# A change to a kernel

A Trainium2 kernel in raw Bass for eight cores. Each change is traced through the code before it is run; then its result is given, and at the end why.

## The inputs

From the reference program:

~~~python
D_MODEL = 2048
BATCH = 2
SEQ = 4096
DEPTH = 1
HEAD_DIM = 128
HEADS_PER_GROUP = 8
DILATED_GROUPS = ((128, 1), (512, 4), (2048, 16))
N_ATTN_GROUPS = len(DILATED_GROUPS)
ATTN_QKV = N_ATTN_GROUPS * HEADS_PER_GROUP * HEAD_DIM
ATTN_OUT = HEADS_PER_GROUP * HEAD_DIM
BLK = 128
ROPE_THETA = 500000.0
ROT_DIM = HEAD_DIM // 4
POOL_SIZES = (2, 4, 8, 16)
POOL_WIDTH = D_MODEL // 2
POOL_GROUP = POOL_WIDTH // len(POOL_SIZES)
IN_COLS = 3 * ATTN_QKV + ATTN_OUT + 2 * POOL_WIDTH + 2 * D_MODEL
NORM_EPS = 1e-6
kernel_name = "hybrid_dilated_attn_pool_gated_merge"
def setup_inputs(seed: int = 0) -> dict:
    key = jax.random.key(seed)
    ks = jax.random.split(key, 12)
    f = jnp.float32
    x = jax.random.normal(ks[0], (BATCH, SEQ, D_MODEL), f)
    norm_gain = 1.0 + 0.02 * jax.random.normal(ks[1], (D_MODEL,), f)
    w_in = jax.random.normal(ks[2], (D_MODEL, IN_COLS), f) * D_MODEL ** -0.5
    b_gates = 0.02 * jax.random.normal(ks[3], (2 * D_MODEL,), f)
    q_norm_gain = 1.0 + 0.02 * jax.random.normal(ks[4], (HEAD_DIM,), f)
    k_norm_gain = 1.0 + 0.02 * jax.random.normal(ks[5], (HEAD_DIM,), f)
    pool_maps = jax.random.normal(ks[6], (len(POOL_SIZES), POOL_GROUP, POOL_GROUP), f) * POOL_GROUP ** -0.5
    pool_scale = 1.0 + 0.1 * jax.random.normal(ks[7], (POOL_WIDTH,), f)
    w_branch_attn = jax.random.normal(ks[8], (ATTN_OUT, D_MODEL), f) * ATTN_OUT ** -0.5
    w_branch_pool = jax.random.normal(ks[9], (POOL_WIDTH, D_MODEL), f) * POOL_WIDTH ** -0.5
    w_out = jax.random.normal(ks[10], (D_MODEL, D_MODEL), f) * D_MODEL ** -0.5
    return {"x": x, "norm_gain": norm_gain, "w_in": w_in, "b_gates": b_gates,
            "q_norm_gain": q_norm_gain, "k_norm_gain": k_norm_gain,
            "pool_maps": pool_maps, "pool_scale": pool_scale,
            "w_branch_attn": w_branch_attn, "w_branch_pool": w_branch_pool, "w_out": w_out}
~~~

## The kernel

This version passes the check below. Parts that the changes do not touch are left out, as marked.

~~~python
import numpy as np
import concourse.bass as bass
import concourse.mybir as mybir
from concourse.bass_utils import run_bass_kernel_spmd
from contextlib import ExitStack
F32 = mybir.dt.float32
BF16 = mybir.dt.bfloat16
AF = mybir.ActivationFunctionType
ALU = mybir.AluOpType
D = 2048
KC = 16
TOWN = 1024
THALO = 2048
NTOK = TOWN + THALO
SEQ = 4096
EPS = 1e-6
NHEAD = 8
SQ128 = float(np.sqrt(128.0))
PRE = 16
UW = PRE + TOWN
CQ, CK, CV, CZA, CU, CZP, CG = 0, 3072, 6144, 9216, 10240, 11264, 12288
C_QG, C_KG, C_PS, C_BG, C_IC = 0, 1, 2, 10, 42
NCST = 42 + 64
M_A, M_B, M_C = 0, 512, 1024
NMSK = 1536
T_G = (0, 1152, 2688)
NTAB = 1152 + 1536 + 3072
SEQ_G = ((1, 2, 0), (2, 1, 0), (1, 2, 0), (2, 1, 0))
UNITS = [(g, 2 * hp + i, n == 0, n == 2) for hp in range(4) for n, g in enumerate(SEQ_G[hp]) for i in range(2)]
TILES = [("o", i) for i in range(9)] + [("h", i) for i in (14, 13, 12)] + [("h", i) for i in range(12)]
U_PARTS = ((0, 347), (347, 347), (694, 346))
NV = (9, 12, 24)
def qk_parts(g, kind):
    own = [("o", 0, 512), ("o", 512, 512)]
    if kind == "q":
        return own
    return {0: [("h", 1920, 128)], 1: [("h", 1536, 512)], 2: [("h", 512 * m, 512) for m in range(4)]}[g] + own
def rope_cuts(g, kind):
    if kind == "q":
        return [(0, 1024)]
    return {0: [(0, 640), (640, 1152)], 1: [(0, 768), (768, 1536)], 2: [(0, 1024), (1024, 2048), (2048, 3072)]}[g]
GATES = {1: 0, 2: 2, 3: 3}
START = [
# ... lines 44 to 55 left out
SMALL = {
# ... lines 57 to 71 left out
def cut_needs(g, kind, c):
    if kind == "q":
        return 1
    return {0: (1, 2), 1: (2, 2), 2: (3, 3, 5)}[g][c]
def order():
    steps = []
    def project(key, between=None):
        for part in range(4):
            steps.append(("mm", key, part))
            steps.extend((between or {}).get(part + 1, ()))
    def front(j):
        return [("sq", j), ("sc", j)]
    def spelled(s):
        if s[0] == "t":
            return [("turn",) + s[1:], ("ev",) + s[1:]]
        return front(s[1]) if s[0] == "f" else [("map",) + s[1:]]
# ... lines 88 to 105 left out
        for blk in (2 * gq, 2 * gq + 1):
# ... lines 107 to 128 left out
    at = {}
    def put(i, quarter, *what):
        at.setdefault((i, quarter), []).extend(what)
# ... lines 132 to 135 left out
    for i, key in enumerate(row):
        put(i, 4, ("end", key))
        if key[0] == "qk":
            u, kind, c = key[1:]
            short = row[i + 1][0] == "qk" and UNITS[row[i + 1][1]][0] == 0 and row[i + 1][2:] == ("k", 0)
            put(i + 1, 4 if short else 2, ("nrm", key))
            g = UNITS[u][0]
            cuts = [n for n in range(len(rope_cuts(g, kind))) if cut_needs(g, kind, n) == c]
            for n in cuts:
                rope = (u, kind, n)
                if g == 2 and kind == "k":
                    put(i + (1, 1, 1)[n], (2, 2, 4)[n], ("rope0",) + rope)
                    put(i + (3, 3, 3)[n], (1, 4, 1)[n], ("rope1",) + rope)
                elif kind == "k":
                    put(i + 1, 4 if short else 2, ("rope0",) + rope)
                    put(i + (2, 3)[n], (4, 1)[n], ("rope1",) + rope)
                else:
                    put(i + 1, 3, ("rope0",) + rope)
                    put(i + 2, 3, ("rope1",) + rope)
# ... lines 155 to 168 left out
    for i, key in enumerate(row):
# ... lines 170 to 184 left out
    def load(src, row, *keys, slot=None):
        if slot is None:
            slot, ctr[0] = ctr[0] % 4, ctr[0] + 1
        loads.append((src, row, slot, keys[-1]))
        for k in keys:
            of.setdefault(k, len(loads) - 1)
    for blk in range(2):
# ... lines 192 to 195 left out
        for blk in (2 * gq, 2 * gq + 1):
# ... lines 197 to 211 left out
    def gate(db):
        for w in range(2):
            load("in", CG + w * D + 128 * db, ("g", db, w, 0), ("g", db, w, 1))
# ... lines 215 to 222 left out
    return loads, of
ZE = ((0, PRE, 512 - PRE), (1, PRE, 512), (0, 512, 512), (0, TOWN, PRE), (1, PRE + 512, 512))
RING = {"pp": 3, "psc": 2, "pnd": 2, "rr": 2, "sq": 2, "E": 3, "pt": 2, "rot": 2}
def taken(step):
    what = step[0]
    if what == "mm" and step[2] == 0:
        return [("psc" if step[1][0] == "ze" and step[1][1] > 2 else "pp", step[1])]
    if what == "end" and step[1][0] in ("zp", "za"):
        return [("rr", step[1])]
    if what == "end" and step[1][0] == "qk":
        return [("sq", step[1])]
    if what == "nrm":
        return [("rr", step[1])]
    if what == "map":
        return [("psc", step)] + ([("pt", step)] if step[2] == 0 else [])
    if what == "y":
        return [("pnd" if step[3] else "psc", step)]
    ring = {"gain": ("pp",), "turn": ("pnd",), "zfin": ("rr",), "s": ("psc", "E"), "p": ("pnd",), "rope0": ("rot",)}
    return [(r, step) for r in ring.get(what, ())]
def emptied(ring, key):
    what = key[0]
# ... lines 244 to 255 left out
        return {"zfin": ("v_zs", ("ze",) + key[1:]), "zp": ("v_pt", ("map",) + key[1:]), "qk": ("v_ks", key),
                "za": ("v_aT", key)}[what]
    if ring == "sq":
        return "ps", key
    if ring == "E":
        return "pv", ("p",) + key[1:]
    if ring == "pt":
        return "d_pt", key[:2]
    return "v_rope", ("rope1",) + key[1:]
def ring_slots(steps):
    slot, before, held = {}, {}, {r: [] for r in RING}
    for step in steps:
        for ring, key in taken(step):
            n = len(held[ring])
            held[ring].append(key)
            slot[ring, key] = n % RING[ring]
            before[ring, key] = held[ring][n - RING[ring]] if n >= RING[ring] else None
    return slot, before
class Counts:
    def __init__(self, known):
        self.known, self.noted, self.total = known, {}, {}
    def up(self, name, key, by):
        self.total[name] = self.total.get(name, 0) + by
        self.noted[name, key] = self.total[name]
        return by
    def on(self, name, key):
        return self.known[name, key] if self.known else 1
SIGNALS = (["pp", "tp", "ps", "sc", "pv", "y", "o"]
# ... lines 284 to 290 left out
def build_program(known=None):
    nc = bass.Bass("TRN2", target_bir_lowering=False)
    xh = nc.dram_tensor("xh", [NTOK, D], F32, kind="ExternalInput").ap()
    w_in = nc.dram_tensor("w_in", [128 * 128, KC * 128], F32, kind="ExternalInput").ap()
    w_y = nc.dram_tensor("w_y", [16 * 128, 16 * 128], F32, kind="ExternalInput").ap()
    w_out = nc.dram_tensor("w_out", [4 * 128, KC * 512], F32, kind="ExternalInput").ap()
    pmaps = nc.dram_tensor("pmaps", [128, 8 * 256], F32, kind="ExternalInput").ap()
    gain = nc.dram_tensor("gain", [1, D], F32, kind="ExternalInput").ap()
    cst_d = nc.dram_tensor("cst", [128, NCST], F32, kind="ExternalInput").ap()
    msk_d = nc.dram_tensor("msk", [128, NMSK], F32, kind="ExternalInput").ap()
    tab_d = nc.dram_tensor("tab", [64, NTAB], F32, kind="ExternalInput").ap()
    out_d = nc.dram_tensor("out", [TOWN, D], F32, kind="ExternalOutput").ap()
    pt_d = nc.dram_tensor("pt_spill", [128, 8 * TOWN], BF16, kind="Internal").ap()
    steps = order()
    loads, load_of = weight_loads()
    slot, before = ring_slots(steps)
    C = Counts(known)
    with ExitStack() as es:
# ... lines 309 to 311 left out
        def place(name, shape, dt, at=None):
            nbytes = int(np.prod(shape[1:])) * (4 if dt == F32 else 2)
            if at is None:
                at = top[0]
                top[0] += ((nbytes + 31) // 32) * 32
            assert at + nbytes <= limit, (name, at, nbytes, limit)
            return nc.alloc_sbuf_tensor_at("s_" + name, shape, dt, offset=at)
        class Zone:
            def __init__(self, at, size):
                self.at, self.end = at, at + size
            def put(self, name, shape, dt):
                t = place(name, shape, dt, at=self.at)
                self.at += ((int(np.prod(shape[1:])) * (4 if dt == F32 else 2) + 31) // 32) * 32
                assert self.at <= self.end, (name, self.at, self.end)
                return t
# ... lines 327 to 330 left out
        aT_at = top[0]
# ... lines 332 to 338 left out
        cst = place("cst", [128, NCST], F32)
        ones = place("ones", [128, 128], BF16)
        halfb = place("halfb", [128, 32], F32)
        sq_t = [place(f"sq{i}", [128, 512], BF16) for i in range(2)]
        rr_t = [place(f"rr{i}", [128, 512], F32) for i in range(2)]
        R_at = top[0]
        R_size = limit - R_at
# ... lines 346 to 362 left out
        zB = Zone(R_at, R_size)
# ... lines 364 to 367 left out
        E_t = [zB.put(f"E{i}", [128, 512], BF16) for i in range(3)]
        ND_t = [zB.put(f"ND{i}", [128, 2, TOWN], F32) for i in range(2)]
        zB.at = max(zB.at, R_at + 5 * 4 * D)
        vS1 = zB.put("vSb", [128, 12, 256], BF16)
        kS[0] = zB.put("kS0", [128, 3072], BF16)
        qS[0] = zB.put("qS0", [128, 1024], BF16)
        rot_t[1] = zB.put("rot1", [64, 1024], BF16)
        rot_t[0] = zB.put("rot0", [64, 1024], BF16)
        vS_t = [vS1, vS2]
        zC = Zone(R_at, R_size)
        mT = zC.put("mT", [128, KC, TOWN], BF16)
        wo = [zC.put("wo0", [128, KC, 512], BF16), None, None, None]
# ... lines 380 to 391 left out
        def psb(name):
            return es.enter_context(nc.psum_tensor("p_" + name, [128, 512], F32))
        pp_t = [psb(f"pp{i}") for i in range(3)]
        pS = psb("pS")
        psc_t = [psb(f"psc{i}") for i in range(2)]
        pnd_t = [psb(f"pnd{i}") for i in range(2)]
        tp_t = [p[:, :].bitcast(BF16) for p in pnd_t]
        bank = {"pp": pp_t, "psc": psc_t, "pnd": pnd_t}
        sem = {k: es.enter_context(nc.semaphore("s_" + k)) for k in SIGNALS}
        def on(name, key):
            return sem[name], C.on(name, key)
        def up(name, key, by=1):
            return sem[name], C.up(name, key, by)
        def free(ring, key):
            held = before[ring, key]
            return None if held is None else on(*emptied(ring, held))
        def held_in(key):
            ring = "psc" if key[0] == "ze" and key[1] > 2 else "pp"
            return bank[ring][slot[ring, key]]
        def columns(key):
            what = key[0]
            if what == "u":
                blk, p = key[1:]
                lo, n = U_PARTS[p] if blk > 1 else (128 * p - 128, 144 if p == 8 else 128)
                return "o", lo, n
            if what == "ze":
                return ("o",) + ZE[key[1]][1:]
            if what == "qk":
                side, lo, n = qk_parts(UNITS[key[1]][0], key[2])[key[3]]
                return side, lo + (PRE if side == "o" else 0), n
            return "o", PRE + 512 * key[-1], 512
# ... lines 423 to 436 left out
        def stored(u, kind, i):
            g = UNITS[u][0]
            t = kS[u % 2] if kind == "k" else qS[u % 2]
            side, lo, n = qk_parts(g, kind)[i]
            if g == 0:
                c0 = (lo - 1920 if side == "h" else 128 + lo) if kind == "k" else lo
                return t[:, c0:c0 + n], 1
            if g == 1:
                t4 = t[:, 0:1536 if kind == "k" else 1024].rearrange("p (r l) -> p r l", r=4)
                c0 = 128 * i
                return t4[:, :, c0:c0 + 128], 4
            if side == "h":
                return t[:, 0:2048].rearrange("p (r l) -> p r l", r=16)[:, :, lo // 16:lo // 16 + 32], 16
            own = t[:, 2048:3072] if kind == "k" else t[:, 0:1024]
            return own.rearrange("p (r l) -> p r l", r=8)[:, :, lo // 8:lo // 8 + 64], 8
        def spread(ap2, q):
            return ap2 if q == 1 else ap2.rearrange("p (l r) -> p r l", r=q)
        MASK = {"A": mskb[:, M_A:M_A + 512], "B": mskb[:, M_B:M_B + 512], "C": mskb[:, M_C:M_C + 512]}
        def batch(u, b):
            g, h = UNITS[u][0], UNITS[u][1]
            ks, qs = kS[u % 2], qS[u % 2]
            vs = vS_t[u // 2 % 2][:, :, 128 * (h % 2):128 * (h % 2) + 128]
            sc, pv = [], []
            if g == 0:
                for qq in range(2):
                    i, e0 = 2 * b + qq, qq * 256
                    q_ap = qs[:, 128 * i:128 * i + 128]
                    sc.append((ks[:, 128 * i:128 * i + 128], q_ap, e0, 128))
                    sc.append((ks[:, 128 * i + 128:128 * i + 256], q_ap, e0 + 128, 128))
                    pv.append((qq * 128, [(vs[:, i, :], e0, 0, 128), (vs[:, i + 1, :], e0 + 128, 0, 128)]))
                return sc, MASK["A" if b == 0 else "B"], pv
            if g == 1:
                ks3 = ks[:, 0:1536].rearrange("p (r l) -> p r l", r=4)
                qs3 = qs[:, 0:1024].rearrange("p (r l) -> p r l", r=4)
                for qq in range(2):
                    e0 = qq * 256
                    q_ap = qs3[:, b, 128 * qq:128 * qq + 128]
                    sc.append((ks3[:, b, 128 * qq:128 * qq + 128], q_ap, e0, 128))
                    sc.append((ks3[:, b, 128 * qq + 128:128 * qq + 256], q_ap, e0 + 128, 128))
                    pv.append((qq * 128, [(vs[:, 3 * b + qq, :], e0, 0, 128), (vs[:, 3 * b + qq + 1, :], e0 + 128, 0, 128)]))
                return sc, MASK["A"], pv
            ksh = ks[:, 0:2048].rearrange("p (r l) -> p r l", r=16)
            kso = ks[:, 2048:3072].rearrange("p (r l) -> p r l", r=8)
            qs3 = qs[:, 0:1024].rearrange("p (r l j) -> p r j l", r=8, j=2)
            for pq in range(2):
                pi, e0 = b + 4 * pq, pq * 256
                sc.append((ksh[:, pi, :], qs3[:, pi, 0, :], e0, 64))
                sc.append((ksh[:, pi + 8, :], qs3[:, pi, 1, :], e0 + 64, 64))
                sc.append((kso[:, pi, :], qs3[:, pi, :, :], e0 + 128, 128))
                pv.append((64 * pq, [(vs[:, 16 + pi, :], e0 + 128, None, 128), (vs[:, pi, :], e0, 0, 64),
                                     (vs[:, pi + 8, :], e0 + 64, 128, 64)]))
            return sc, MASK["C"], pv
        def sums(u, b, bank_ap):
            g, NDs = UNITS[u][0], ND_t[UNITS[u][1] % 2]
            if g == 0:
                return NDs[:, :, 256 * b:256 * b + 256], bank_ap.rearrange("p (w c) -> p w c", w=2)
            if g == 1:
                return (NDs[:].rearrange("p w (l r) -> p w r l", r=4)[:, :, b, :],
                        bank_ap.rearrange("p (w c) -> p w c", w=2))
            return (NDs[:].rearrange("p w (l s b) -> p w s b l", s=4, b=4)[:, :, :, b, :],
                    bank_ap.rearrange("p (w s l) -> p w s l", w=2, s=4))
        def rows_of(u, kind):
            return kS[u % 2] if kind == "k" else qS[u % 2]
        def rope_table(u, kind, c, row):
            g = UNITS[u][0]
            c0, c1 = rope_cuts(g, kind)[c]
            if g == 1 and kind == "q":
                return tab[row:row + 32, T_G[1]:T_G[2]].rearrange("p (r l) -> p r l", r=4)[:, :, 128:384]
            t0 = T_G[g] + c0 + (0 if kind == "k" else {0: 128, 2: 2048}[g])
            return tab[row:row + 32, t0:t0 + c1 - c0]
        def x_buffer(j):
            return j % 4 if j < 9 else (j - 8) % 3
        def pe_program(t):
            v_of = {}
            def quarter(key, part):
                what = key[0]
                ring = "psc" if what == "ze" and key[1] > 2 else "pp"
                P = held_in(key)
                _, _, ws, _ = loads[load_of[key]]
                if part == 0:
                    if free(ring, key):
                        t.wait_ge(*free(ring, key))
                    t.wait_ge(*on(f"d_w{ws}", load_of[key]))
                    if what == "v":
                        t.wait_ge(*on(f"d_w{ws + 1}", load_of[key] + 1))
                if what == "v":
# ... lines 523 to 525 left out
                    if part == 0 and pair == 0 and n == 0:
                        t.wait_ge(*on("a_tp", ("turn", 11, 0)))
                        t.wait_ge(*on("v_tp", ("turn", 11, 1)))
                        t.wait_ge(*on("a_h16", 0))
                    if part == 0 and pair == 0 and n == 1:
                        t.wait_ge(*on("a_tp", ("turn", 23, 0)))
                        t.wait_ge(*on("v_tp", ("turn", 23, 1)))
                    c = part // 2
                    if 2 * pair + c >= len(v_of[n]):
# ... lines 535 to 556 left out
            for step in steps:
# ... lines 558 to 581 left out
                elif what == "map":
# ... lines 583 to 590 left out
                    P = psc_t[slot["psc", step]]
                    for k2 in range(2):
                        ins = t.matmul(P[:], lhsT=pm[:, 2 * gq + k2, 128 * half:128 * half + 128],
                                       rhs=dT[:, 2 * gq + k2, 512 * m:512 * m + 512], start=k2 == 0, stop=k2 == 1)
                    ins.then_inc(*up("sc", step))
                elif what == "nrm":
                    key = step[1]
                    n = columns(key)[2]
                    t.wait_ge(*on("a_sq", key))
                    if nrm_before[key]:
                        t.wait_ge(*on("a_rr", ("ln", nrm_before[key])))
                    t.matmul(pS[:, 0:n], lhsT=ones[:], rhs=sq_t[slot["sq", key]][:, 0:n], start=True,
                             stop=True).then_inc(*up("ps", key))
                elif what == "s":
                    u, b = step[1:]
                    if free("psc", step):
                        t.wait_ge(*free("psc", step))
                    if b == 0:
                        t.wait_ge(*on("v_rope", ("rope1", u, "q", 0)))
                    P = psc_t[slot["psc", step]]
                    for k_ap, q_ap, e0, n in batch(u, b)[0]:
                        ins = t.matmul(P[:, e0:e0 + n], lhsT=k_ap, rhs=q_ap, start=True, stop=True)
                    ins.then_inc(*up("sc", step))
                elif what == "p":
                    u, b = step[1:]
                    t.wait_ge(*free("pnd", step))
                    t.wait_ge(*on("v_E", (u, b)))
                    if b == 0 and u % 2 == 0:
                        t.wait_ge(*on("a_v", ("v", u // 2, (NV[UNITS[u][0]] - 1) // 2)))
                    P = pnd_t[slot["pnd", step]]
                    E = E_t[slot["E", ("s", u, b)]]
                    for c0, jobs in batch(u, b)[2]:
                        for of_ones in range(2):
                            for ji, (v_ap, e0, oc, n) in enumerate(jobs):
                                if oc is None:
# ... lines 626 to 630 left out
                                ins = t.matmul(o_ap, lhsT=ones[:] if of_ones else v_ap, rhs=E[:, e0:e0 + n],
                                               start=ji == 0, stop=ji == len(jobs) - 1)
                    ins.then_inc(*up("pv", step))
                elif what == "y":
                    db, m, br = step[1:]
# ... lines 636 to 648 left out
                elif what == "o":
# ... lines 650 to 658 left out
                    P = (pp_t + [pS])[n % 4]
                    for db in range(KC):
                        if n == 0 and db == KC - 1:
                            t.wait_ge(*on("v_mT", KC - 1))
                        ins = t.matmul(P[:], lhsT=mT[:, db, 128 * tt:128 * tt + 128], rhs=wo[cg][:, db, :],
                                       start=db == 0, stop=db == KC - 1)
                    ins.then_inc(*up("o", n))
        normed = [s[1] for s in steps if s[0] == "nrm"]
        nrm_before = {k: (normed[i - 1] if i else None) for i, k in enumerate(normed)}
        def act_program(a):
            def silu(key, P, n, ready):
                R = rr_t[slot["rr", key]][:, 0:n]
                if free("rr", key):
                    a.wait_ge(*free("rr", key))
                a.wait_ge(*ready)
                a.activation(out=R, in_=P, func=AF.Exp, scale=-1.0).then_inc(*up("a_si", (key, 0)))
                a.wait_ge(*on("a_si", (key, 0)))
                a.activation(out=R, in_=R, func=AF.Ln, bias=1.0).then_inc(*up("a_si", (key, 1)))
                a.wait_ge(*on("a_si", (key, 1)))
                a.activation(out=R, in_=R, func=AF.Exp, scale=-1.0).then_inc(*up("a_si", (key, 2)))
            a.dma_start(out=grow[:], in_=gain).then_inc(*up("d_gr", 0, 16))
            a.wait_ge(*on("v_one", "ones"))
            a.activation(out=halfb[:, 0:1], in_=ones[:, 0:1], func=AF.Square).then_inc(*up("a_hb", 0))
            for step in steps:
# ... lines 683 to 729 left out
                elif what == "end" and step[1][0] == "v":
                    key = step[1]
                    n, pair = key[1:]
                    k = min(2, NV[UNITS[2 * n][0]] - 2 * pair)
                    a.wait_ge(*on("pp", key))
                    if n == 0 and pair == 0:
                        a.wait_ge(*on("v_dT", 7))
                    if n > 1 and pair == 0:
                        a.wait_ge(*on("pv", ("p", 2 * n - 3, 3)))
                    a.copy(out=vS_t[n % 2][:, 2 * pair:2 * pair + k, :],
                           in_=held_in(key)[:, 0:256 * k].rearrange("p (t c) -> p t c", c=256)).then_inc(*up("a_v", key))
                elif what == "end" and step[1][0] == "qk":
                    key = step[1]
                    n = columns(key)[2]
                    a.wait_ge(*on("pp", key))
                    if free("sq", key):
                        a.wait_ge(*free("sq", key))
                    a.activation(out=sq_t[slot["sq", key]][:, 0:n], in_=held_in(key)[:, 0:n],
                                 func=AF.Square).then_inc(*up("a_sq", key))
                elif what == "nrm":
                    key = step[1]
                    n = columns(key)[2]
                    R = rr_t[slot["rr", key]][:, 0:n]
                    a.wait_ge(*free("rr", key))
                    a.wait_ge(*on("ps", key))
                    a.activation(out=R, in_=pS[:, 0:n], func=AF.Ln,
                                 bias=float(128 * EPS)).then_inc(*up("a_rr", ("ln", key)))
                    a.wait_ge(*on("a_rr", ("ln", key)))
                    a.activation(out=R, in_=R, func=AF.Exp, scale=-0.5).then_inc(*up("a_rr", key))
                elif what == "s":
                    u, b = step[1:]
                    if u == 0 and b == 0:
                        a.wait_ge(*on("tp", ("turn", 23, 1)))
                    if free("E", step):
                        a.wait_ge(*free("E", step))
                    a.wait_ge(*on("sc", step))
                    a.activation(out=E_t[slot["E", step]][:], in_=psc_t[slot["psc", step]][:], func=AF.Exp,
                                 scale=SQ128).then_inc(*up("a_E", step))
                elif what == "p" and UNITS[step[1]][2]:
                    u, b = step[1:]
                    h = UNITS[u][1]
                    if b == 0 and h > 1:
                        a.wait_ge(*on("v_aT", ("za", h - 2, 1)))
                    a.wait_ge(*on("pv", step))
                    o_ap, i_ap = sums(u, b, pnd_t[slot["pnd", step]][:])
                    a.copy(out=o_ap, in_=i_ap).then_inc(*up("a_nd", step))
                elif what == "inv":
                    h = step[1]
                    den = ND_t[h % 2][:, 1, :]
                    a.wait_ge(*on("v_nd", ("p", last_unit[h], 3)))
                    a.activation(out=den, in_=den, func=AF.Ln).then_inc(*up("a_in", (h, 0)))
                    a.wait_ge(*on("a_in", (h, 0)))
                    a.activation(out=den, in_=den, func=AF.Exp, scale=-1.0).then_inc(*up("a_in", (h, 1)))
# ... lines 783 to 804 left out
        def dve_program(v):
# ... lines 806 to 828 left out
            def spread_gain(q):
                step = ("gain", q)
                v.wait_ge(*on("pp", step))
                v.tensor_copy(out=gb[:, 512 * q:512 * q + 512],
                              in_=pp_t[slot["pp", step]][:]).then_inc(*up("v_gb", step))
# ... lines 834 to 836 left out
            for step in steps:
# ... lines 838 to 878 left out
                elif what == "end" and step[1][0] in ("zp", "za"):
                    key = step[1]
                    R = rr_t[slot["rr", key]]
                    v.wait_ge(*on("a_si", (key, 2)))
                    v.tensor_tensor(out=R[:], in0=held_in(key)[:], in1=R[:], op=ALU.mult).then_inc(*up("v_z", key))
                elif what == "map":
# ... lines 885 to 889 left out
                    v.wait_ge(*(on("v_zs", ("ze", 4)) if eb < 2 else on("v_z", ("zp", eb, m))))
                    v.wait_ge(*on("sc", step))
                    v.scalar_tensor_tensor(out=pt_t[slot["pt", ("map", eb, 0)]][:, ms],
                                           in0=psc_t[slot["psc", step]][:],
                                           scalar=cst[:, C_PS + eb:C_PS + eb + 1], in1=s_ap, op0=ALU.mult,
                                           op1=ALU.mult).then_inc(*up("v_pt", step))
                elif what == "nrm":
                    key = step[1]
                    u, kind, i = key[1:]
                    n = columns(key)[2]
                    o_ap, q = stored(u, kind, i)
                    gcol = C_KG if kind == "k" else C_QG
                    if u == 0 and kind == "q" and i == 0:
                        v.wait_ge(*on("d_pt0", ("map", 6)))
                        v.wait_ge(*on("d_pt1", ("map", 7)))
                    if u == 1 and kind == "k" and i == 0:
                        v.wait_ge(*on("tp", ("turn", 23, 1)))
                    if u > 1 and kind == "k" and i == 0:
                        v.wait_ge(*on("sc", ("s", u - 2, 3)))
                    v.wait_ge(*on("a_rr", key))
                    v.scalar_tensor_tensor(out=o_ap, in0=spread(held_in(key)[:, 0:n], q), scalar=cst[:, gcol:gcol + 1],
                                           in1=spread(rr_t[slot["rr", key]][:, 0:n], q), op0=ALU.mult,
                                           op1=ALU.mult).then_inc(*up("v_ks", key))
                elif what == "rope1":
                    u, kind, c = step[1:]
# ... lines 915 to 918 left out
                    def shaped(x):
                        return x.rearrange("p (r l) -> p r l", r=4) if g == 1 and kind == "q" else x
# ... lines 921 to 927 left out
                    v.tensor_tensor(out=shaped(R[0:32, 0:n]), in0=shaped(R[32:64, 0:n]), in1=rope_table(u, kind, c, 32),
                                    op=ALU.mult).then_inc(*up("v_rope", (step, 0)))
                    v.tensor_tensor(out=o_ap, in0=o_ap, in1=rope_table(u, kind, c, 0),
                                    op=ALU.mult).then_inc(*up("v_rope", (step, 1)))
                    v.wait_ge(*on("v_rope", (step, 1)))
                    v.tensor_tensor(out=o_ap, in0=o_ap, in1=shaped(R[0:32, 0:n]),
                                    op=ALU.add).then_inc(*up("v_rope", step))
                elif what == "s":
                    u, b = step[1:]
                    E = E_t[slot["E", step]]
                    if u == 0 and b == 0:
                        v.wait_ge(*on("d_msk", 0))
                    v.wait_ge(*on("a_E", step))
                    v.tensor_tensor(out=E[:], in0=E[:], in1=batch(u, b)[1], op=ALU.mult).then_inc(*up("v_E", (u, b)))
                elif what == "p" and not UNITS[step[1]][2]:
                    u, b = step[1:]
                    if b == 0:
                        p = unit_before[u]
                        v.wait_ge(*on("a_nd" if UNITS[p][2] else "v_nd", ("p", p, 3)))
                    v.wait_ge(*on("pv", step))
                    o_ap, i_ap = sums(u, b, pnd_t[slot["pnd", step]][:])
                    v.tensor_tensor(out=o_ap, in0=i_ap, in1=o_ap, op=ALU.add).then_inc(*up("v_nd", step))
                elif what == "inv":
                    h = step[1]
                    v.wait_ge(*on("a_in", (h, 1)))
                    v.tensor_tensor(out=ND_t[h % 2][:, 0, :], in0=ND_t[h % 2][:, 0, :], in1=ND_t[h % 2][:, 1, :],
                                    op=ALU.mult).then_inc(*up("v_in", h))
                elif what == "zm":
                    h, m = step[1:]
                    key = ("za", h, m)
                    ms = slice(512 * m, 512 * m + 512)
                    v.wait_ge(*on("v_in", h))
                    v.wait_ge(*on("v_z", key))
                    v.tensor_tensor(out=aT[:, h, ms], in0=ND_t[h % 2][:, 0, ms], in1=rr_t[slot["rr", key]][:],
                                    op=ALU.mult).then_inc(*up("v_aT", key))
                    if h == 5 and m == 1:
                        v.wait_ge(*on("a_hb", 0))
# ... lines 965 to 987 left out
        def free_pt(step):
            held = before["pt", step]
            return on(f"d_pt{slot['pt', step]}", ("map", held[1]))
        def pool_program(g):
            def weights(i):
                src, row, ws, _ = loads[i]
                rows = (w_in if src == "in" else w_y)[row:row + 128, :].rearrange("p (k c) -> p k c", k=KC)
                earlier = [k for k in range(i) if loads[k][2] == ws]
                if earlier:
                    last = loads[earlier[-1]][3]
                    g.wait_ge(*on("y" if last[0] == "y" else "pp", last))
                g.dma_start(out=wx[:] if ws == 4 else wr[:, ws], in_=rows).then_inc(*up(f"d_w{ws}", i, 16))
            def output_weights(cg, piece):
                g.dma_start(out=wo[cg][:, 4 * piece:4 * piece + 4, :],
                            in_=w_out[cg * 128:(cg + 1) * 128, piece * 2048:(piece + 1) * 2048].rearrange(
                                "p (k c) -> p k c", k=4)).then_inc(*up(f"d_wo{cg}", piece, 16))
# ... lines 1004 to 1039 left out
            def tokens(j):
                side, ti = TILES[j]
                i = x_buffer(j)
                if j == 8:
                    s.dma_start(out=xt_t[i][0:16, :], in_=xh[NTOK - 16:NTOK, :]).then_inc(*up(f"d_x{i}", j, 16))
                    s.dma_start(out=xt_t[i][16:128, :], in_=xh[THALO - 128:THALO - 16, :]).then_inc(*up("d_x8", 0, 16))
                    return
                row = ti * 128 if side == "h" else THALO - PRE + ti * 128
                s.dma_start(out=xt_t[i][:], in_=xh[row:row + 128, :]).then_inc(*up(f"d_x{i}", j, 16))
# ... lines 1049 to 1092 left out
            def _(t):
                pe_program(t)
            @block.scalar
            def _(a):
                act_program(a)
            @block.vector
            def _(v):
                dve_program(v)
            @block.gpsimd
            def _(g):
                pool_program(g)
            @block.sync
            def _(s):
                sp_program(s)
# ... lines 1107 to 1150 left out
_NC_CACHE = {}
# ... lines 1152 to 1166 left out
    for core in range(8):
# ... lines 1168 to 1174 left out
        cst = np.zeros((128, NCST), np.float32)
# ... lines 1176 to 1184 left out
    for core in range(8):
# ... lines 1186 to 1189 left out
~~~

## The check

Each version is built for the chip and then run in the instruction-level simulator with its race detector on. The run must end, and the outputs must be finite and agree with the reference within bounds. A version can fail by a data race, a semaphore race, a deadlock, NaN or inf, wrong values, a read of memory that it has not written, or a refusal by the build. The simulator fills memory that was never written with NaN and refuses most reads of bytes that still belong to an earlier tile. The race detector takes semaphore waits and drains, with what follows from them, as order. Queue order serves between TensorE's matmuls and transposes, except in the row-tile case below; on another engine it does not order a compute instruction's write after an earlier compute instruction's read, whatever the distance. It also counts as data races, when nothing orders them, two engines on one PSUM bank and 32-partition quadrant, reads included; two matmuls from different row tiles of one tiling mode into one bank and quadrant; and two Pool instructions in which different Q7 cores both read or both write the same 16 partitions, the cores being counted from each operand's start partition. A wait on an engine's compute instruction covers its earlier compute instructions. Most reads of SBUF or PSUM bytes last written under another tensor's name are refused, padding included.

## Change 1, to the kernel above

~~~diff
--- before.py
+++ after.py
@@ -73,6 +73,14 @@
     if kind == "q":
         return 1
     return {0: (1, 2), 1: (2, 2), 2: (3, 3, 5)}[g][c]
+def key_blocks(g, c):
+    if g == 0:
+        return [(0, 0, 1)] if c == 0 else [(4 * c - 3 + m, 128 * m, 1) for m in range(4)]
+    if g == 1:
+        return [(3 * r + c, r, 4) for r in range(4)]
+    return [(r, r, 16) for r in range(16)] if c == 3 else [(16 + r, r, 8) for r in range(8)]
+def last_kn(g):
+    return 5 if g == 2 else 2
 def order():
     steps = []
     def project(key, between=None):
@@ -138,17 +146,20 @@
         if key[0] == "qk":
             u, kind, c = key[1:]
             short = row[i + 1][0] == "qk" and UNITS[row[i + 1][1]][0] == 0 and row[i + 1][2:] == ("k", 0)
-            put(i + 1, 4 if short else 2, ("nrm", key))
             g = UNITS[u][0]
+            if kind == "q":
+                put(i + 1, 4 if short else 2, ("nrm", key))
+            elif g < 2 or c in (3, 5):
+                put(i + 1, 2, ("kn", u, c))
             cuts = [n for n in range(len(rope_cuts(g, kind))) if cut_needs(g, kind, n) == c]
             for n in cuts:
                 rope = (u, kind, n)
                 if g == 2 and kind == "k":
-                    put(i + (1, 1, 1)[n], (2, 2, 4)[n], ("rope0",) + rope)
-                    put(i + (3, 3, 3)[n], (1, 4, 1)[n], ("rope1",) + rope)
+                    put(i + 1, 1, ("rope0",) + rope)
+                    put(i + 2, (1, 4, 1)[n], ("rope1",) + rope)
                 elif kind == "k":
-                    put(i + 1, 4 if short else 2, ("rope0",) + rope)
-                    put(i + (2, 3)[n], (4, 1)[n], ("rope1",) + rope)
+                    put(i + 1, 1, ("rope0",) + rope)
+                    put(i + 2, (1, 4)[n] if g else 1, ("rope1",) + rope)
                 else:
                     put(i + 1, 3, ("rope0",) + rope)
                     put(i + 2, 3, ("rope1",) + rope)
@@ -223,6 +234,8 @@
     return loads, of
 ZE = ((0, PRE, 512 - PRE), (1, PRE, 512), (0, 512, 512), (0, TOWN, PRE), (1, PRE + 512, 512))
 RING = {"pp": 3, "psc": 2, "pnd": 2, "rr": 2, "sq": 2, "E": 3, "pt": 2, "rot": 2}
+def far_keys(key):
+    return key[0] == "qk" and UNITS[key[1]][0] == 2 and key[2] == "k" and key[3] < 4
 def taken(step):
     what = step[0]
     if what == "mm" and step[2] == 0:
@@ -230,7 +243,7 @@
     if what == "end" and step[1][0] in ("zp", "za"):
         return [("rr", step[1])]
     if what == "end" and step[1][0] == "qk":
-        return [("sq", step[1])]
+        return [] if far_keys(step[1]) else [("sq", step[1])]
     if what == "nrm":
         return [("rr", step[1])]
     if what == "map":
@@ -256,7 +269,9 @@
         return {"zfin": ("v_zs", ("ze",) + key[1:]), "zp": ("v_pt", ("map",) + key[1:]), "qk": ("v_ks", key),
                 "za": ("v_aT", key)}[what]
     if ring == "sq":
-        return "ps", key
+        if key[2] == "q":
+            return "ps", key
+        return "ps", ("kn", key[1], 5 if UNITS[key[1]][0] == 2 else key[3])
     if ring == "E":
         return "pv", ("p",) + key[1:]
     if ring == "pt":
@@ -339,7 +354,9 @@
         cst = place("cst", [128, NCST], F32)
         ones = place("ones", [128, 128], BF16)
         halfb = place("halfb", [128, 32], F32)
-        sq_t = [place(f"sq{i}", [128, 512], BF16) for i in range(2)]
+        sq = place("sq", [128, 1024], BF16)
+        sq_t = [sq[:, 512 * i:512 * i + 512] for i in range(2)]
+        sqh = place("sqh", [128, THALO], BF16, at=aT_at + 6 * TOWN * 2)
         rr_t = [place(f"rr{i}", [128, 512], F32) for i in range(2)]
         R_at = top[0]
         R_size = limit - R_at
@@ -373,6 +390,7 @@
         qS[0] = zB.put("qS0", [128, 1024], BF16)
         rot_t[1] = zB.put("rot1", [64, 1024], BF16)
         rot_t[0] = zB.put("rot0", [64, 1024], BF16)
+        kn_t = [zB.put(f"kn{i}", [128, 24], F32) for i in range(2)]
         vS_t = [vS1, vS2]
         zC = Zone(R_at, R_size)
         mT = zC.put("mT", [128, KC, TOWN], BF16)
@@ -464,7 +482,7 @@
                     sc.append((ks[:, 128 * i:128 * i + 128], q_ap, e0, 128))
                     sc.append((ks[:, 128 * i + 128:128 * i + 256], q_ap, e0 + 128, 128))
                     pv.append((qq * 128, [(vs[:, i, :], e0, 0, 128), (vs[:, i + 1, :], e0 + 128, 0, 128)]))
-                return sc, MASK["A" if b == 0 else "B"], pv
+                return sc, [(0, 128, 2 * b), (128, 256, 2 * b + 1), (384, 128, 2 * b + 2)], MASK["A" if b == 0 else "B"], pv
             if g == 1:
                 ks3 = ks[:, 0:1536].rearrange("p (r l) -> p r l", r=4)
                 qs3 = qs[:, 0:1024].rearrange("p (r l) -> p r l", r=4)
@@ -474,18 +492,20 @@
                     sc.append((ks3[:, b, 128 * qq:128 * qq + 128], q_ap, e0, 128))
                     sc.append((ks3[:, b, 128 * qq + 128:128 * qq + 256], q_ap, e0 + 128, 128))
                     pv.append((qq * 128, [(vs[:, 3 * b + qq, :], e0, 0, 128), (vs[:, 3 * b + qq + 1, :], e0 + 128, 0, 128)]))
-                return sc, MASK["A"], pv
+                return sc, [(0, 128, 3 * b), (128, 256, 3 * b + 1), (384, 128, 3 * b + 2)], MASK["A"], pv
             ksh = ks[:, 0:2048].rearrange("p (r l) -> p r l", r=16)
             kso = ks[:, 2048:3072].rearrange("p (r l) -> p r l", r=8)
             qs3 = qs[:, 0:1024].rearrange("p (r l j) -> p r j l", r=8, j=2)
+            blocks = []
             for pq in range(2):
                 pi, e0 = b + 4 * pq, pq * 256
+                blocks += [(e0, 64, pi), (e0 + 64, 64, pi + 8), (e0 + 128, 128, 16 + pi)]
                 sc.append((ksh[:, pi, :], qs3[:, pi, 0, :], e0, 64))
                 sc.append((ksh[:, pi + 8, :], qs3[:, pi, 1, :], e0 + 64, 64))
                 sc.append((kso[:, pi, :], qs3[:, pi, :, :], e0 + 128, 128))
                 pv.append((64 * pq, [(vs[:, 16 + pi, :], e0 + 128, None, 128), (vs[:, pi, :], e0, 0, 64),
                                      (vs[:, pi + 8, :], e0 + 64, 128, 64)]))
-            return sc, MASK["C"], pv
+            return sc, blocks, MASK["C"], pv
         def sums(u, b, bank_ap):
             g, NDs = UNITS[u][0], ND_t[UNITS[u][1] % 2]
             if g == 0:
@@ -597,10 +617,22 @@
                     key = step[1]
                     n = columns(key)[2]
                     t.wait_ge(*on("a_sq", key))
-                    if nrm_before[key]:
-                        t.wait_ge(*on("a_rr", ("ln", nrm_before[key])))
+                    t.wait_ge(*sums_read(step))
                     t.matmul(pS[:, 0:n], lhsT=ones[:], rhs=sq_t[slot["sq", key]][:, 0:n], start=True,
                              stop=True).then_inc(*up("ps", key))
+                elif what == "kn":
+                    u, c = step[1:]
+                    g = UNITS[u][0]
+                    t.wait_ge(*on("a_sq", ("qk", u, "k", c)))
+                    if c == (3 if g == 2 else 0):
+                        t.wait_ge(*sums_read(step))
+                    squares = {2: sqh if c == 3 else sq}.get(g)
+                    if g < 2:
+                        squares = sq_t[slot["sq", ("qk", u, "k", c)]]
+                    for n, c0, dist in key_blocks(g, c):
+                        ins = t.matmul(pS[:, n:n + 1], lhsT=squares[:, c0:c0 + 127 * dist + 1:dist], rhs=ones[:, 0:1],
+                                       start=True, stop=True)
+                    ins.then_inc(*up("ps", step))
                 elif what == "s":
                     u, b = step[1:]
                     if free("psc", step):
@@ -619,7 +651,7 @@
                         t.wait_ge(*on("a_v", ("v", u // 2, (NV[UNITS[u][0]] - 1) // 2)))
                     P = pnd_t[slot["pnd", step]]
                     E = E_t[slot["E", ("s", u, b)]]
-                    for c0, jobs in batch(u, b)[2]:
+                    for c0, jobs in batch(u, b)[3]:
                         for of_ones in range(2):
                             for ji, (v_ap, e0, oc, n) in enumerate(jobs):
                                 if oc is None:
@@ -663,8 +695,13 @@
                         ins = t.matmul(P[:], lhsT=mT[:, db, 128 * tt:128 * tt + 128], rhs=wo[cg][:, db, :],
                                        start=db == 0, stop=db == KC - 1)
                     ins.then_inc(*up("o", n))
-        normed = [s[1] for s in steps if s[0] == "nrm"]
-        nrm_before = {k: (normed[i - 1] if i else None) for i, k in enumerate(normed)}
+        sum_steps = [s for s in steps if s[0] == "nrm" or (s[0] == "kn" and s[2] == last_kn(UNITS[s[1]][0]))]
+        first_sums = on("v_one", "ones")
+        def sums_read(step):
+            if step[0] == "kn":
+                step = ("kn", step[1], last_kn(UNITS[step[1]][0]))
+            i = sum_steps.index(step)
+            return on("a_rr", ("ln", sum_steps[i - 1])) if i else first_sums
         def act_program(a):
             def silu(key, P, n, ready):
                 R = rr_t[slot["rr", key]][:, 0:n]
@@ -742,9 +779,22 @@
                     key = step[1]
                     n = columns(key)[2]
                     a.wait_ge(*on("pp", key))
-                    if free("sq", key):
-                        a.wait_ge(*free("sq", key))
-                    a.activation(out=sq_t[slot["sq", key]][:, 0:n], in_=held_in(key)[:, 0:n],
+                    if far_keys(key):
+                        u, i = key[1], key[3]
+                        if i == 0:
+                            far = [v for v in range(u) if UNITS[v][0] == 2]
+                            if far:
+                                a.wait_ge(*on("ps", ("kn", far[-1], 3)))
+                            else:
+                                a.wait_ge(*on("sc", ("map", 7, 1)))
+                                a.wait_ge(*on("v_pt", ("map", 7, 1)))
+                        o_ap = sqh[:, 512 * i:512 * i + 512]
+                    else:
+                        if free("sq", key):
+                            a.wait_ge(*free("sq", key))
+                        o_ap = sq_t[slot["sq", key]][:, 0:n]
+                        assert not (UNITS[key[1]][0] == 2 and key[2] == "k") or slot["sq", key] == key[3] - 4
+                    a.activation(out=o_ap, in_=held_in(key)[:, 0:n],
                                  func=AF.Square).then_inc(*up("a_sq", key))
                 elif what == "nrm":
                     key = step[1]
@@ -753,8 +803,8 @@
                     a.wait_ge(*free("rr", key))
                     a.wait_ge(*on("ps", key))
                     a.activation(out=R, in_=pS[:, 0:n], func=AF.Ln,
-                                 bias=float(128 * EPS)).then_inc(*up("a_rr", ("ln", key)))
-                    a.wait_ge(*on("a_rr", ("ln", key)))
+                                 bias=float(128 * EPS)).then_inc(*up("a_rr", ("ln", step)))
+                    a.wait_ge(*on("a_rr", ("ln", step)))
                     a.activation(out=R, in_=R, func=AF.Exp, scale=-0.5).then_inc(*up("a_rr", key))
                 elif what == "s":
                     u, b = step[1:]
@@ -763,8 +813,25 @@
                     if free("E", step):
                         a.wait_ge(*free("E", step))
                     a.wait_ge(*on("sc", step))
-                    a.activation(out=E_t[slot["E", step]][:], in_=psc_t[slot["psc", step]][:], func=AF.Exp,
-                                 scale=SQ128).then_inc(*up("a_E", step))
+                    if b == 0:
+                        a.wait_ge(*on("a_rr", ("kn", u)))
+                    for e0, n, blk in batch(u, b)[1]:
+                        ins = a.activation(out=E_t[slot["E", step]][:, e0:e0 + n], in_=psc_t[slot["psc", step]][:, e0:e0 + n],
+                                           func=AF.Exp, scale=kn_t[u % 2][:, blk:blk + 1])
+                    ins.then_inc(*up("a_E", step))
+                elif what == "kn" and step[2] == last_kn(UNITS[step[1]][0]):
+                    u = step[1]
+                    n = (9, 12, 24)[UNITS[u][0]]
+                    K = kn_t[u % 2][:, 0:n]
+                    if u == 0:
+                        a.wait_ge(*on("tp", ("turn", 23, 1)))
+                    if u > 1:
+                        a.wait_ge(*on("a_E", ("s", u - 2, 3)))
+                    a.wait_ge(*on("ps", step))
+                    a.activation(out=K, in_=pS[:, 0:n], func=AF.Ln, bias=float(128 * EPS)).then_inc(*up("a_rr", ("ln", step)))
+                    a.wait_ge(*on("a_rr", ("ln", step)))
+                    a.activation(out=K, in_=K, func=AF.Exp, scale=-0.5,
+                                 bias=float(np.log(SQ128))).then_inc(*up("a_rr", ("kn", u)))
                 elif what == "p" and UNITS[step[1]][2]:
                     u, b = step[1:]
                     h = UNITS[u][1]
@@ -893,21 +960,28 @@
                                            in0=psc_t[slot["psc", step]][:],
                                            scalar=cst[:, C_PS + eb:C_PS + eb + 1], in1=s_ap, op0=ALU.mult,
                                            op1=ALU.mult).then_inc(*up("v_pt", step))
+                elif what == "end" and step[1][0] == "qk" and step[1][2] == "k":
+                    key = step[1]
+                    u, _, i = key[1:]
+                    n = columns(key)[2]
+                    o_ap, q = stored(u, "k", i)
+                    if u == 1 and i == 0:
+                        v.wait_ge(*on("tp", ("turn", 23, 1)))
+                    if u > 1 and i == 0:
+                        v.wait_ge(*on("sc", ("s", u - 2, 3)))
+                    v.wait_ge(*on("a_sq", key))
+                    v.tensor_scalar_mul(out=o_ap, in0=spread(held_in(key)[:, 0:n], q),
+                                        scalar1=cst[:, C_KG:C_KG + 1]).then_inc(*up("v_ks", key))
                 elif what == "nrm":
                     key = step[1]
                     u, kind, i = key[1:]
                     n = columns(key)[2]
                     o_ap, q = stored(u, kind, i)
-                    gcol = C_KG if kind == "k" else C_QG
-                    if u == 0 and kind == "q" and i == 0:
+                    if u == 0 and i == 0:
                         v.wait_ge(*on("d_pt0", ("map", 6)))
                         v.wait_ge(*on("d_pt1", ("map", 7)))
-                    if u == 1 and kind == "k" and i == 0:
-                        v.wait_ge(*on("tp", ("turn", 23, 1)))
-                    if u > 1 and kind == "k" and i == 0:
-                        v.wait_ge(*on("sc", ("s", u - 2, 3)))
                     v.wait_ge(*on("a_rr", key))
-                    v.scalar_tensor_tensor(out=o_ap, in0=spread(held_in(key)[:, 0:n], q), scalar=cst[:, gcol:gcol + 1],
+                    v.scalar_tensor_tensor(out=o_ap, in0=spread(held_in(key)[:, 0:n], q), scalar=cst[:, C_QG:C_QG + 1],
                                            in1=spread(rr_t[slot["rr", key]][:, 0:n], q), op0=ALU.mult,
                                            op1=ALU.mult).then_inc(*up("v_ks", key))
                 elif what == "rope1":
@@ -938,7 +1012,7 @@
                     if u == 0 and b == 0:
                         v.wait_ge(*on("d_msk", 0))
                     v.wait_ge(*on("a_E", step))
-                    v.tensor_tensor(out=E[:], in0=E[:], in1=batch(u, b)[1], op=ALU.mult).then_inc(*up("v_E", (u, b)))
+                    v.tensor_tensor(out=E[:], in0=E[:], in1=batch(u, b)[2], op=ALU.mult).then_inc(*up("v_E", (u, b)))
                 elif what == "p" and not UNITS[step[1]][2]:
                     u, b = step[1:]
                     if b == 0:
@@ -957,6 +1031,8 @@
                     key = ("za", h, m)
                     ms = slice(512 * m, 512 * m + 512)
                     v.wait_ge(*on("v_in", h))
+                    if h == 6 and m == 0:
+                        v.wait_ge(*on("ps", ("kn", 19, 3)))
                     v.wait_ge(*on("v_z", key))
                     v.tensor_tensor(out=aT[:, h, ms], in0=ND_t[h % 2][:, 0, ms], in1=rr_t[slot["rr", key]][:],
                                     op=ALU.mult).then_inc(*up("v_aT", key))
~~~

### Trace

1. The hunks in order.
 - `key_blocks`, `last_kn`: map key parts to pS columns.
 - `order()`: `nrm` stays for q, `("kn", u, c)` serves k; rope steps come earlier.
 - `far_keys`, `taken`, `emptied`: far group-2 keys leave ring sq; k entries are freed by a `kn`.
 - Placement: `sq` [128,1024] with two views, `sqh` over aT heads 6 and 7, `kn_t` (two, 96 bytes each) in zB.
 - `batch` returns four items.
 - PE: `kn` matmuls into pS, and `sums_read`.
 - ACT: far squares to `sqh`, `kn` Ln/Exp, Exp split by block with a pointer scale.
 - DVE: raw k times gain stored at `end`; `nrm` for q; mask index 2; a wait before head 6.

2. Do the pS columns match the score blocks?
 - Group 0: c=0 gives column 0, c=1 columns 1–4, c=2 columns 5–8, nine in all. Batch b uses 2b, 2b+1, 2b+2; for b=3 these are 6, 7, 8, and `ks` blocks i and i+1 agree.
 - Group 1: column 3r+c, slice r : r+509 : 4, at most 512 at r=3. `stored` puts residue r of part c at row r, columns 128c on, so `3 * b + qq` names it.
 - Group 2 far: r : r+2033 : 16, ending at 2048 for r=15. Own: r : r+1017 : 8, ending at 1024. Columns 0–15 and 16–23 match `ksh[:, pi]`, `ksh[:, pi + 8]`, `kso[:, pi]`.
 - The counts 9, 12 and 24 are all written before `pS[:, 0:n]` is read.

3. Does `start=True` per column destroy earlier columns? The Trainium skill's PSUM page says first_mm clears bits and not data over the bank. Each column is one complete matmul with nothing to accumulate later, so the earlier values stay.

4. Is the arithmetic kept? Formerly k carried 1/sqrt(ss+128·EPS) and Exp carried SQ128. Now `K = exp(-0.5*ln(...) + log(SQ128))`, which is SQ128/sqrt. Score rows are keys, so a per-partition scale is the right axis. RoPE is linear, so a key may be rotated before its scale. A zero halo key gives scale about 1000 times score 0, finite, then masked.

5. Does the four-item tuple reach every printed consumer? PE `s` takes [0], ACT [1], DVE [2], PE `p` [3]. Blocks cover 0–511: 128+256+128, or twice 64+64+128. E is therefore fully written.

6. Ring sq. UNITS begins with two group-1 units: 3 k + 2 q each, ten entries, so u=2 k4 gets slot 0 and k5 slot 1. Each hp adds 10+8+10=28 entries, and a preceding pair of units is always even, so the assertion holds for u=2, 6, 14 and 18 with k before q. For u=3, u=2 adds four, even again. k4 and k5 are freed by `kn` c=5 at (i+1, 2), before q0's `end` at (i+1, 4). Group-1 k0 is freed by `kn` 0 one row before k2's `end`. This ring does not block itself when the parts follow in row order.

7. Can pS be overwritten before ACT reads it? The first `kn` of a unit waits on the previous sum step's `("ln", ...)`; both writers now key it by `step`, and `sum_steps` holds the same tuples. For u=0 it waits on `v_one`. Between `kn` c=0 and the last c, could a q `nrm` intervene? q1 at row i has `nrm` at i+1, quarter 2 or 4; the next unit's `kn` 0 is at i+2 quarter 2 or later. Its own q0 `nrm` comes after the last `kn`. ACT reads only after `ps` of that last step. No other engine shares the bank then.

8. The pp bank of a k part: PE writes, ACT squares after `pp`, DVE multiplies after `a_sq`, so ACT and DVE never meet in the bank. `v_ks` is still raised under the same key. The bank-release branch of `emptied` is left out.

9. kS reuse: the removed `nrm` waits reappear at `end`: `tp` turn 23 for u=1 and `sc` of `("s", u - 2, 3)` for u>1. The d_pt waits stay with q. RoPE: group 2 takes rot slots for cuts 0 and 1 at i+1, frees them at i+2 quarters 1 and 4, and cut 2 enters at i+3 quarter 1. Group 1 frees both before q's rope0. Group 0 frees cut 0 in the same quarter in which cut 1 enters. No slot is asked for twice.

10. `sqh` sits at aT_at + 12288, 4096 bytes: exactly heads 6 and 7. The first writer, u=2, waits on `sc` and `v_pt` of map (7,1); u=3 waits on `ps` of `("kn", 2, 3)`. The last far unit is 19, since hp=3 starts at 18 with group 2. DVE's `zm` h=6 waits on `("kn", 19, 3)` before writing aT; h=7 follows that wait. y then reads bytes last written under aT.

11. `kn_t`: `K` is reused two units later, after `a_E` of s(u-2,3), and Exp with b=0 waits on `a_rr` ("kn", u), so ACT's own RAW and WAR have semaphores. The intermediate Exps lack an increment, but the last one's covers earlier ones on that queue. Could ACT wait for its own later work? That needs s(u-2,3) to follow unit u's last `kn`. Score placement is left out, yet three k rows pass before this wait, so the printed rows give no cycle.

12. u=0 `kn` on ACT waits for `tp` turn 23, while ACT evicts half 0 of turns 9 to 23. Were turn 23 so late in `steps` that PE first needs an increment that ACT raises behind this wait, the two would stall on each other. The placement lines for the turns (`START`, `SMALL`) are left out. Printed evidence only bounds it: DVE waits for turn 23 at u=1 k0. This remains open, not shown.

13. Operands: strided bf16 stationary, an N=1 moving operand, and a [128,1] fp32 scale are ordinary; the ScalarE page names scale pointers as legal. The bias log(SQ128) is a float like 128·EPS. `tensor_scalar_mul` reads PSUM fp32 and writes SBUF bf16. The zB sum cannot be formed; growth is 192 bytes. The waits for the late output weights, which may reuse the `kn_t` area, are left out.

14. No printed line gives a certain fault. The open risks are the placement of turn 23 ahead of the first `kn` (a hang) and overlays of `kn_t` (a race). The riskiest new access is `sqh` inside aT, closed by `v.wait_ge(*on("ps", ("kn", 19, 3)))` at one end and the map waits at the other. The forecast is that the version passes.

Verdict before the run: it passes the check (chance of passing: 66 in 100).

### Result

The version passed the check. It also gave the right result on a Trainium2 chip.

## Why change 1 passed

A near version failed with a data race:

~~~text
PsumBankConflict: PSUM bank conflict (core 0): DVE READ(p_pp2) and the earlier Activation READ(p_pp2) both use PSUM bank 2, partitions 0-31, and nothing orders them: the earlier instruction is Activation instruction #182 and engine DVE is only synchronized with Activation instructions through #179.
Prior Instruction I-12670 : ACT Activation out=[dt.bfloat16@s_sq_54_set:[[1024, 128], [1, 512]]] in=[dt.float32@p_pp2_set:[[512, 128], [1, 512]], 0, 1, 0] func=ActivationFunctionType.Square  update:S[s_a_sq]++1
[cut]
~~~

From that version to this one:

~~~diff
--- before.py
+++ after.py
@@ -537,7 +537,4 @@
                     if free(ring, key):
                         t.wait_ge(*free(ring, key))
-                        held = before[ring, key]
-                        if held[0] == "qk" and held[2] == "k":
-                            t.wait_ge(*on("a_sq", held))
                     t.wait_ge(*on(f"d_w{ws}", load_of[key]))
                     if what == "v":
@@ -973,5 +970,5 @@
                     if u > 1 and i == 0:
                         v.wait_ge(*on("sc", ("s", u - 2, 3)))
-                    v.wait_ge(*on("pp", key))
+                    v.wait_ge(*on("a_sq", key))
                     v.tensor_scalar_mul(out=o_ap, in0=spread(held_in(key)[:, 0:n], q),
                                         scalar1=cst[:, C_KG:C_KG + 1]).then_inc(*up("v_ks", key))
~~~

The riskiest place is the bank that holds a k part. Two engines now read it at `end`: ACT runs `AF.Square` from `held_in(key)`, and DVE runs `v.tensor_scalar_mul(out=o_ap, in0=spread(held_in(key)[:, 0:n], q), ...)`. Both only read, yet the check counts two engines on one PSUM bank and quadrant as a race, reads included. The Trainium skill's PSUM page gives the same rule and reports measured collisions for ScalarE read against VectorE read, with wrong data.

`v.wait_ge(*on("a_sq", key))` keeps them apart: the Square raises `a_sq` when it completes, and it itself waited on `pp`, so the one wait covers the matmul too.

The near version had `v.wait_ge(*on("pp", key))` there. That orders DVE behind PE only. Its message names a DVE read of `p_pp2`, Activation instruction #182, a Square into `s_sq`, and DVE synchronized only through #179. The message's text for the DVE instruction is cut, but the Square writes `s_sq`, so the bank holds a q or a k part. A q part's DVE read waits on `a_rr`, which follows its Square, so the unordered read is the k part's `tensor_scalar_mul`. The PE wait on `a_sq` that the repair removes held back only the next write of a k part's bank and could not order these two reads.

The other new risks also have closing lines: `sums_read` guards `pS`, and the waits on `("map", 7, 1)` and `("kn", 19, 3)` bound `sqh` inside aT.

The trace in hindsight. Step 8 decided it: "ACT and DVE never meet in the bank", by `a_sq`, is exactly what the near version lacked. The trace's recounts hold: 9, 12 and 24 columns, slices ending at 512, 2048 and 1024, 28 ring entries per `hp`, 4096 bytes at 12288, 192 bytes of growth.

Steps 8, 11, 12 and 13 rest partly on left-out lines: the bank-release branch, score placement, the turns' placement, late output weights. The pass settles that ACT's wait for turn 23 at the first unit's last `kn` does not hang, and that the checker finds no race over `kn_t`. The chip run gave the right result as well.

To carry over. When a change gives a PSUM bank a second reading engine, check that one reader's wait covers the other's completion and not merely the matmul's, because two reads of one bank and quadrant that nothing orders also collide.
